# A change to a kernel

A Trainium2 kernel in raw Bass. Each change is traced through the code before it is run; then its result is given, and at the end why.

## The inputs

From the reference program:

~~~python
D_MODEL = 2048
BATCH = 1
SEQ = 256
DEPTH = 1
DEC_BATCH = 8
DEC_SEQ = 4
PAST_LEN = 2048
PAGE_SIZE = 128
N_META = 16
D_CONV = D_MODEL
CONV_W = 3
GLA_HEADS = 4
GLA_DK = D_MODEL // 2 // GLA_HEADS
GLA_DV = D_MODEL // GLA_HEADS
GLA_HK = GLA_HEADS * GLA_DK
GLA_HV = GLA_HEADS * GLA_DV
GATE_RANK = 16
GATE_NORM = 16.0
CHUNK = 64
D_FF = 4 * D_MODEL
ALPHA = (2 * DEPTH) ** 0.25
BETA = (8 * DEPTH) ** -0.25
EPS = 1e-5
SPLITS = (D_CONV, D_CONV, D_CONV, GLA_HK, GLA_HK, GLA_HV, GLA_HV, GATE_RANK, D_MODEL, D_MODEL)
D_IN_PROJ = D_CONV * 3 + GLA_HK * 2 + GLA_HV * 2 + GATE_RANK + D_MODEL * 2
kernel_name = 'gated_conv_gla_hybrid_step'
_drawn_inputs = setup_inputs
def setup_inputs(seed: int = 0) -> dict:
    key = jax.random.key(seed)
    ks = jax.random.split(key, 20)
    f32 = jnp.float32
    n = lambda k, shape, s: jax.random.normal(k, shape, f32) * s
    return {
        'x_prompt': n(ks[0], (BATCH, SEQ, D_MODEL), 1.0),
        'x_sample': n(ks[1], (DEC_BATCH, DEC_SEQ, D_MODEL), 1.0),
        'state_conv': n(ks[2], (DEPTH, DEC_BATCH, CONV_W - 1, D_CONV), 1.0),
        'state_gla': n(ks[3], (DEPTH, DEC_BATCH, GLA_HEADS, GLA_DK, GLA_DV), 1.0),
        'meta': n(ks[4], (N_META, D_MODEL), 1.0),
        'ln_in_w': 1.0 + n(ks[5], (D_MODEL,), 0.02),
        'ln_in_b': n(ks[6], (D_MODEL,), 0.02),
        'w_in': n(ks[7], (DEPTH, D_MODEL, D_IN_PROJ), D_MODEL ** -0.5),
        'conv_w': n(ks[8], (DEPTH, CONV_W, D_CONV), CONV_W ** -0.5),
        'w_a2': n(ks[9], (DEPTH, GATE_RANK, GLA_HK), GATE_RANK ** -0.5),
        'b_a2': n(ks[10], (DEPTH, GLA_HK), 0.1),
        'gn_w': 1.0 + n(ks[11], (DEPTH, GLA_DV), 0.02),
        'w_o': n(ks[12], (DEPTH, D_MODEL, D_MODEL), BETA * D_MODEL ** -0.5),
        'ln1_w': 1.0 + n(ks[13], (DEPTH, D_MODEL), 0.02),
        'ln1_b': n(ks[14], (DEPTH, D_MODEL), 0.02),
        'w1': n(ks[15], (DEPTH, D_MODEL, D_FF), D_MODEL ** -0.5),
        'w2': n(ks[16], (DEPTH, D_FF, D_MODEL), BETA * D_FF ** -0.5),
        'ln2_w': 1.0 + n(ks[17], (DEPTH, D_MODEL), 0.02),
        'ln2_b': n(ks[18], (DEPTH, D_MODEL), 0.02),
    }
def setup_inputs(seed=0):
    import zlib
    import numpy as np
    out = dict(_drawn_inputs(seed))
    spreads = {}
    factors = {'gn_w': 8.0, 'ln1_b': 2.674, 'ln2_w': 2.819, 'ln2_b': 2.841}
    for name, (base, spread) in spreads.items():
        noise = np.random.default_rng([zlib.crc32(name.encode()), seed]).standard_normal(out[name].shape)
        drawn = base * np.exp(spread * noise) if base else spread * noise
        out[name] = __import__('jax').numpy.asarray(drawn.astype(out[name].dtype))
    for name, factor in factors.items():
        out[name] = (out[name] * factor).astype(out[name].dtype)
    return out
~~~

## The kernel

This version passes the check below. Parts that the changes do not touch are left out, as marked.

~~~python
from contextlib import ExitStack
import concourse.bass as bass
from concourse import mybir
F32 = mybir.dt.float32
F32R = mybir.dt.float32r
BF16 = mybir.dt.bfloat16
ALU = mybir.AluOpType
ACT = mybir.ActivationFunctionType
AX_X = mybir.AxisListType.X
P = 128
D = 2048
KT = D // P
META, SEQ = 16, 256
NSEQ, DSEQ = 8, 4
DEC = NSEQ * DSEQ
PROMPT = META + SEQ
T = PROMPT + DEC
N = T - META
HEADS, DK, DV = 4, 256, 512
DT = DK // P
RANK = 16
# ... lines 22 to 26 left out
NB = GW // P
UK = 2
UNITS = KT // UK
SLOTS = 4
HG = 8
CHUNK = 128
BAND = 64
BLOCK = 32
# ... lines 35 to 69 left out
STACK = 2 * BLOCK + RANK
STACKED = [slice(r, r + RANK) for r in (0, BLOCK, 2 * BLOCK)]
def build(nc, x_prompt, x_sample, state_conv, state_gla, meta, ln_in_w, ln_in_b, w_in, conv_w,
# ... lines 73 to 75 left out
    with ExitStack() as ctx:
        scope = [ctx]
        def sb(name, shape, dt=F32):
            return scope[-1].enter_context(nc.sbuf_tensor(name, shape, dt))
        def sem(name):
            return ctx.enter_context(nc.semaphore(name))
# ... lines 82 to 105 left out
        wa2_rows = sb("wa2_rows", [STACK, DK])
        wa2s = sb("wa2s", [STACK, DK], F32R)
# ... lines 108 to 111 left out
        o2_low, o2_sum = sb("o2_low", [O2_W, DV]), sb("o2_sum", [O2_W, DV])
        def phase(alloc):
            with ExitStack() as inner:
                scope.append(inner)
                got = alloc()
                scope.pop()
            return got
        def start_buffers():
            return (sb("xrow", [P, 2, D]), sb("wa1", [P, KT, P]), sb("wa1_parts", [P, KT, WA_W], F32R),
                    sb("a1_low", [RANK, T]), sb("a1_full", [RANK, T]), sb("hf", [P, HF_SLOTS, T]), sb("prow", [P, P]), sb("strow", [P, SM_W]),
                    sb("stats_in", [P, 2, 4, 6]), sb("unused", [P, D // 2]), sb("x_small", [P, D // 2]),
                    sb("row_pairs", [P, P]), sb("sums", [P, 2]), sb("sm_mean", [P, 1]), sb("sm_var", [P, 1]),
# ... lines 124 to 135 stand in the diff
                S=sb("S", [P, DT, DV]), S0=sb("S0", [P, S0_SLOTS, DT, DV]), uD=sb("uD", [P, NB, NSEQ, 6]),
                tails=sb("tails", [P, NB, 18]), ebl=sb("ebl", [P, DT, 11]),
# ... lines 138 to 146 stand in the diff
            return (sb("f_hi", [P, KT, N], F32R), sb("f_lo", [P, KT, N], F32R), sb("stage", [P, NB, N]),
                    sb("pair", [P, 2, NB, N]), sb("diag", [P, 2, NTT, TT]), sb("yrow", [P, NTP, D]),
                    sb("ln_w_row", [P, D]), sb("ln_rows", [2, D]), sb("nb_parts", [P, NTP, 5], F32R),
                    sb("nb_cols", [5, SEQ], F32R), sb("wb_cols", [P, NB, 2]),
                    sb("dev_sum", [P, N]), sb("sq_sum", [P, N]), sb("first_mean", [P, N]),
# ... lines 152 to 157 left out
        f_hi, f_lo, stage, pair, diag, yrow, ln_w_row, ln_rows, nb_parts, nb_cols, wb_cols, \
            dev_sum, sq_sum, first_mean, first_rows, delta, delta_sq, \
            y_small, ln_w_small, ln_b_small, quads, sm_stats, sm_mv, sm_dev, sm_part, sm_neg, sm_total, sm_scale_of, sm_shift = \
            phase(tail_buffers)
# ... lines 162 to 164 left out
        gbank = [ctx.enter_context(nc.psum_tensor(f"gbank{n}", [P, 512], F32)) for n in range(4)]
# ... lines 166 to 172 left out
        g_full = [sem(f"g_full{n}") for n in range(4)]
        g_free = [sem(f"g_free{n}") for n in range(4)]
# ... lines 175 to 201 left out
        wa2_ready = sem("wa2_ready")
        stacks_clear = sem("stacks_clear")
        v2_hi_ready = sem("v2_hi_ready")
        k2_hi_ready = sem("k2_hi_ready")
        last_ready = sem("last_ready")
# ... lines 207 to 232 left out
        cb_used = sem("cb_used")
        ga_used = sem("ga_used")
        silu_ready = sem("silu_ready")
        gated_ready = sem("gated_ready")
        ss_ready = sem("ss_ready")
# ... lines 238 to 243 stand in the diff
        S_final = sem("S_final")
        S_stored = sem("S_stored")
# ... lines 246 to 301 left out
        def g_filled(h, k, use):
            return g_index(h, k, use) + 1
        def g_emptied(h, k, use):
            return g_index(h, k, use) + 1
        def g_available(h, k, use):
            return g_index(h, k, use)
# ... lines 308 to 319 left out
        def split_hi(act, g, i, with_k=None):
# ... lines 321 to 331 left out
            nc.scalar.activation(w_hi[:, s, :, :], raw[:, s, :, :], ACT.Copy).then_inc(hi_ready, 1)
        def split_lo(dve, g, i):
            s = i % SLOTS
            dve.wait_ge(hi_ready, UNITS * g + i + 1)
            nc.vector.tensor_tensor(w_lo[:, s, :, :], raw[:, s, :, :], w_hi[:, s, :, :].bitcast(F32),
                                    ALU.subtract).then_inc(lo_ready, 1)
# ... lines 338 to 464 left out
        def _(pe):
# ... lines 466 to 536 left out
            def level(h, k, c, c0, w, entries, use):
                pe.wait_ge(g_free[k], g_available(h, k, use))
# ... lines 539 to 545 left out
            def block_levels(h, c, entries, use, out):
                pe.wait_ge(g_free[c], g_available(h, c, use))
# ... lines 548 to 555 left out
            def large_levels(c):
                for buf, L in enumerate(LEVELS[4:]):
                    for r in range(0, CHUNK, 2 * L):
                        for d in range(DT):
                            x = lev[:, buf, d, c * CHUNK + r:c * CHUNK + r + 2 * L]
# ... lines 561 to 563 left out
            def state_update(h, use, keys, vals):
                for d in range(DT):
                    pe.wait_ge(g_free[1 + d], g_available(h, 1 + d, use))
                    nc.tensor.matmul(gbank[1 + d][:, :], keys[:, d, :], vals, start=True, stop=True)\
                        .then_inc(g_full[1 + d], 1)
            def seq_read(h, i):
                if i == 0:
                    pe.wait_ge(g_free[3], g_available(h, 3, "o2"))
                    alone(pe)
                s = i % S0_SLOTS
                pe.wait_ge(s0_landed[s], 16 * (len(range(s, NSEQ, S0_SLOTS)) * h + i // S0_SLOTS + 1))
                for d in range(DT):
                    for n in range(NB):
# ... lines 577 to 582 stand in the diff
                for n in range(NB):
                    last = transpose(src[0](n), src[1](n), rows)
                last.then_inc(g_full[k], 1)
            def o_transposed(h, c):
                rows_to_features(h, 0, f"o{c}T", (lambda n: gbank[0][:, n * P:(n + 1) * P],
                                                  lambda n: vtok[:, c, n * P:(n + 1) * P]), P)
            def last_chunk(h):
                half = DV // 2
                def out(q):
                    return gbank[3][64 * q:64 * q + O2_W, P:P + half]
                for q in range(2):
                    nc.tensor.matmul(out(q), att[0:48, 2, 64:64 + O2_W], vtok[0:48, 2, q * half:(q + 1) * half],
                                     start=True, stop=False)
                for d in range(DT):
                    for q in range(2):
                        last = nc.tensor.matmul(out(q), q_dec[:, d, :], S[:, d, q * half:(q + 1) * half],
                                                start=False, stop=(d == DT - 1))
                last.then_inc(g_full[3], 1)
            def sequences(h, j):
                if j not in PIECE_SEQS:
                    return None
                def after(unit):
# ... lines 605 to 611 left out
                    if j == 7:
# ... lines 613 to 620 left out
                        if unit == 5:
                            last_chunk(h)
                        if unit == 6:
                            for d in range(DT):
                                pe.wait_ge(last_ready, h + 1)
                                pe.wait_ge(g_free[1 + d], g_available(h, 1 + d, "s2"))
                                nc.tensor.matmul(gbank[1 + d][:, :], k2[:, d, :], v2[:, :],
                                                 start=True, stop=True).then_inc(g_full[1 + d], 1)
                return after
            def seq_write(h, i):
                pe.wait_ge(kms_ready, NSEQ * h + i + 1)
                state_update(h, f"d{i}", kms[:, i % 2, :, :], vstk[:, :])
            for h in range(HEADS):
                for j in range(HG):
# ... lines 635 to 638 left out
                    if j == 0:
                        pe.wait_ge(wa2_ready, h + 1)
                        pe.wait_ge(a1_ready, 1)
                        for d in range(DT):
                            pe.wait_ge(g_free[d], g_available(h, d, f"z{d}"))
                            nc.tensor.matmul(gbank[d][:, 0:T], wa2s[:, d * P:(d + 1) * P], a1T[:, :],
                                             start=True, stop=True).then_inc(g_full[d], 1)
                    if j == 2:
# ... lines 647 to 651 left out
                        level(h, 2, 2, 2 * CHUNK, 48, [None, 0, 1, 2], "lev_a2").then_inc(g_full[2], 1)
                        pe.wait_ge(qk_pool, 5 * h + 4)
                        pe.wait_ge(g_free[3], g_available(h, 3, "kT"))
# ... lines 655 to 660 left out
                    if j == 3:
                        for c, w in enumerate([CHUNK, CHUNK, 48]):
                            pe.wait_ge(g_free[c], g_available(h, c, f"v{c}"))
# ... lines 664 to 668 left out
                        pe.wait_ge(g_free[3], g_available(h, 3, "vst"))
                        for n in range(NB):
                            last = transpose(gbank[3][0:96, n * P:(n + 1) * P], vst[:, n, :].bitcast(F32), P)
                        last.then_inc(g_full[3], 1)
                    if j == 4:
# ... lines 674 to 677 left out
                        level(h, 2, 2, 2 * CHUNK, 48, [3], "lev_b2")
                        for d in range(DT):
                            last = transpose(gbank[2][0:16, P + d * P:P + (d + 1) * P],
                                             kh[:, d, 2 * CHUNK:PROMPT], P)
                        last.then_inc(g_full[2], 1)
                        pe.wait_ge(qk_pool, 5 * h + 5)
                        pe.wait_ge(g_free[3], g_available(h, 3, "kst"))
                        for d in range(DT):
                            last = transpose(gbank[3][0:96, d * P:(d + 1) * P], kst[:, d, :].bitcast(F32), P)
# ... lines 687 to 704 stand in the diff
            mix_part = lambda i: (f_ready, i // 2 + 1)
            def sums_by_row(out, at, columns):
                for t in range(NTT):
# ... lines 708 to 710 left out
            def first_means():
                pe.wait_ge(first_summed, 1)
                pe.wait_ge(g_free[3], G_END[3])
                nc.tensor.matmul(gbank[3][:, 0:N], ones[:, :], dev_sum[:, :], start=True, stop=True).then_inc(g_full[3], 1)
# ... lines 715 to 787 left out
        def _(act):
# ... lines 789 to 796 left out
            nc.scalar.activation(sm_mean[0:HALVES, :], gbank[3][0:HALVES, 0:1], ACT.Copy).then_inc(sm_var_copied, 1)
# ... lines 798 to 805 left out
            nc.scalar.activation(params[:, :], gbank[0][:, 0:P_ALL], ACT.Copy).then_inc(g_free[0], 1)
# ... lines 807 to 814 left out
            for i in range(UNITS):
# ... lines 816 to 829 left out
                if i == 2:
                    act.wait_ge(wa1_landed, 16)
                    act.wait_ge(const_ready, 1)
                    nc.scalar.activation(wa1_parts[:, :, 0:RANK], wa1[:, :, 0:RANK], ACT.Copy).then_inc(wa1_split, 1)
# ... lines 834 to 838 left out
            nc.scalar.activation(a1_low[:, :], gbank[3][WA_LO:WA_W, 0:T], ACT.Copy).then_inc(a1_low_ready, 1)
# ... lines 840 to 844 left out
            def normalise(h, c, k, use, rows, summed=None):
                o = gbank[k] if summed is None else summed
                act.wait_ge(g_full[k], g_filled(h, k, use))
# ... lines 848 to 850 left out
                if summed is None:
                    act.wait_ge(g_full[2], g_filled(h, 2, f"s{c}"))
# ... lines 853 to 855 left out
            def rows_back(h, k, use, w, skip, at):
                act.wait_ge(g_full[k], g_filled(h, k, use))
                for n in range(NB):
                    last = nc.scalar.activation(onT[:, n, at:at + w - skip], gbank[k][:, n * w + skip:(n + 1) * w],
                                                ACT.Copy, scale=params[:, P_GN + n:P_GN + n + 1])
# ... lines 861 to 869 left out
            def merged_hi(k):
                act.wait_ge(m_ready, HEADS if k == HEADS - 1 else HEADS - 1)
                nc.scalar.activation(f_hi[:, NB * k:NB * (k + 1), :], mix[:, NB * k:NB * (k + 1), :], ACT.Copy)\
                    .then_inc(fhi_ready, 1)
            def head(h, final=False):
                for j in range(HG):
# ... lines 876 to 881 stand in the diff
                            rows_back(h, 0, "o1T", CHUNK, 0, CHUNK - META)
                        if j == 1 and i > SLOTS:
                            exp_level(h, i - SLOTS - 1)
                        if j == 3 and i < 7:
                            lv = i - SLOTS
                            act.wait_ge(dist_ready, 7 * h + 4 + lv + 1)
                            nc.scalar.activation(lev[:, lv, :, 0:2 * CHUNK], lev[:, lv, :, 0:2 * CHUNK], ACT.Exp,
                                                 scale=1.0 / 16).then_inc(exp_ready, 1)
                    for i in range(SLOTS - 1):
                        split_hi(act, g + 1, i, with_k=(h if j == 0 else None))
                        if j == 7 and i == 1:
                            act.wait_ge(g_full[0], g_filled(h, 0, "tail"))
                            nc.scalar.activation(tailrow, gbank[0][0:18, :], ACT.Copy).then_inc(g_free[0], 1)
                        if final and j == 7 and i == 2:
                            merged_hi(0)
                        if j == 7 and i == 1:
                            act.wait_ge(g_full[3], g_filled(h, 3, "o2"))
                            for n in range(NB):
                                nc.scalar.activation(o2_low[0:DEC, n * P:(n + 1) * P],
                                                     gbank[3][DEC * n:DEC * (n + 1), 0:P], ACT.Copy)
# ... lines 902 to 933 left out
                    if j == 6:
                        for n in range(NB):
                            act.wait_ge(bank_full, banks_full(g, n))
                            nc.scalar.activation(Fs[:, n, :], bank[n][:, 0:N], ACT.Sigmoid)
                            nc.scalar.activation(QK[:, n, 0:N], bank[n][:, 0:N], ACT.Copy).then_inc(bank_free[n], 1)
# ... lines 939 to 944 left out
                    if j == 0:
                        for d in range(DT):
                            act.wait_ge(g_full[d], g_filled(h, d, f"z{d}"))
# ... lines 948 to 956 left out
                    if j == 2:
                        act.wait_ge(tail_stored, 32 * h + 1)
                        act.wait_ge(g_full[3], g_filled(h, 3, "kT"))
                        nc.scalar.activation(ktok[:, :, :, :], gbank[3][:, :], ACT.Copy).then_inc(g_free[3], 1)
                    if j == 3:
# ... lines 962 to 968 stand in the diff
                        act.wait_ge(g_full[3], g_filled(h, 3, "vst"))
                        nc.scalar.activation(vstk[:, :], gbank[3][0:96, :], ACT.Copy).then_inc(g_free[3], 1)
                    if j == 4:
                        act.wait_ge(g_full[3], g_filled(h, 3, "kst"))
                        nc.scalar.activation(kstk[:, :, :], gbank[3][0:96, 0:DK], ACT.Copy).then_inc(g_free[3], 1)
                    if j in (5, 6):
                        for i in PIECE_SEQS[j]:
                            store_state(h, i)
                        normalise(h, j - 5, 0, f"o{j - 5}", CHUNK)
                    if j == 7:
                        act.wait_ge(g_free[2], g_emptied(h, 2, "s2"))
                        act.dma_start(gla_prompt[0, 0, bass.ds(h, 1), :, :].rearrange("o (d p) v -> p (o d) v", p=P),
                                      S[:, :, :]).then_inc(S_stored, 16)
# ... lines 982 to 985 left out
                        act.wait_ge(g_full[3], g_filled(h, 3, "o2T"))
# ... lines 987 to 1028 left out
            def affine(i):
# ... lines 1030 to 1041 left out
                nc.scalar.activation(x_hi[:, a:e, META:T], mix[:, a:e, :], ACT.Copy).then_inc(x1hi_ready, 1)
# ... lines 1043 to 1045 left out
            nc.scalar.activation(pair[:, 1, 0, :], gbank[3][:, 0:N], ACT.Copy).then_inc(mean_copied, 1)
# ... lines 1047 to 1063 left out
            def relu_group(g):
                for n in range(NB):
                    act.wait_ge(bank_full, banks_full(g, n))
                    nc.scalar.activation(pair[:, 0, n, :], bank[n][:, 0:N], ACT.Relu).then_inc(bank_free[n], 1)
# ... lines 1068 to 1091 left out
            nc.scalar.activation(nb_cols[:, :], gbank[3][0:5, 0:SEQ], ACT.Copy).then_inc(nb_cols_ready, 1)
# ... lines 1093 to 1100 left out
        def _(dve):
# ... lines 1102 to 1136 left out
            for i in range(UNITS):
                for k in (UK * i, UK * i + 1):
# ... lines 1139 to 1142 left out
                    nc.vector.tensor_tensor(x_lo[:, k, :], hf[:, k % HF_SLOTS, :], x_hi[:, k, :].bitcast(F32),
                                            ALU.subtract).then_inc(x_lo_ready, 1)
                split_lo(dve, 0, i)
                if i == 2:
                    dve.wait_ge(wa1_split, 1)
                    nc.vector.tensor_tensor(wa1_parts[:, :, WA_LO:WA_W], wa1[:, :, 0:RANK],
                                            wa1_parts[:, :, 0:RANK].bitcast(F32), ALU.subtract).then_inc(wa1_split, 1)
# ... lines 1150 to 1153 left out
            nc.vector.tensor_copy(a1T[STACKED[0], :], a1_full[:, :]).then_inc(a1_step, 1)
# ... lines 1155 to 1160 left out
            def distance(h, lv, L, hi):
# ... lines 1162 to 1164 left out
                nc.vector.tensor_tensor(out, b, ref, ALU.subtract).then_inc(dve_step, 1)
# ... lines 1166 to 1170 left out
            def small_levels(h, k, use, rows, w, msk, sums):
                if k > 0:
                    dve.wait_ge(sc1_ready, 3 * h + k)
                dve.wait_ge(g_full[k], g_filled(h, k, use))
# ... lines 1175 to 1180 left out
            def large_levels(h, c):
                if c > 0:
                    dve.wait_ge(att_ready, 3 * h + c)
                dve.wait_ge(g_full[c], g_filled(h, c, f"lev_b{c}"))
                nc.vector.tensor_tensor(att[:, c, :], gbank[c][:, 0:CHUNK], mask[:, 4, :], ALU.mult).then_inc(g_free[c], 1)
# ... lines 1186 to 1190 left out
                last.then_inc(att_ready, 1)
            def seq_state(h, i):
# ... lines 1193 to 1195 left out
                for d in range(DT):
                    dve.wait_ge(g_full[1 + d], g_filled(h, 1 + d, f"d{i}"))
# ... lines 1198 to 1200 left out
            def prompt_state(h, c):
                for d in range(DT):
                    dve.wait_ge(g_full[1 + d], g_filled(h, 1 + d, f"s{c}"))
                    if c == 0:
                        if d == 0:
                            dve.wait_ge(S_stored, 16 * h + 1)
                        nc.vector.tensor_copy(S[:, d, :], gbank[1 + d][:, :]).then_inc(g_free[1 + d], 1)
# ... lines 1208 to 1218 left out
            def head(h, final=False):
# ... lines 1220 to 1224 left out
                for j in range(HG):
                    g = HG * h + j
                    for i in range(UNITS if g == 0 else SLOTS, UNITS):
# ... lines 1228 to 1236 left out
                        if j == 3 and i < 7:
                            lv = 4 + i - SLOTS
                            if i == SLOTS:
                                dve.wait_ge(g_full[3], g_filled(h, 3, "kT"))
# ... lines 1241 to 1243 left out
                            negative(lv - 4, 2 * CHUNK).then_inc(dist_ready, 1)
# ... lines 1245 to 1248 left out
                        if j == 4 and i > SLOTS:
# ... lines 1250 to 1252 left out
                            for n in ([0], [1, 2], [3])[i - SLOTS - 1]:
                                for t in range(CW):
                                    w = params[:, bass.ds(P_CW + KT * t + NB * h + n, 1)]
                                    off = CONV0 + t
                                    y, yd = B[:, n, 0:SEQ], B[:, n, SEQ:N].rearrange("p (i t) -> p i t", t=DSEQ)
# ... lines 1258 to 1265 left out
                                                                              op0=ALU.mult, op1=ALU.add)
                                    if t < CW - 1:
# ... lines 1268 to 1273 stand in the diff
                            nc.vector.tensor_tensor(B[:, :, 0:N], B[:, :, 0:N], V[:, :, 0:N], ALU.mult)\
                                .then_inc(cb_used, 1)
                        if j == 6 and i == SLOTS:
                            dve.wait_ge(bank_free[NB - 1], bank_frees(g - 1))
                            dve.wait_ge(cb_used, h + 1)
                            nc.vector.tensor_tensor(B[:, :, 0:N], B[:, :, 0:N], A[:, :, 0:N], ALU.mult)\
                                .then_inc(ga_used, 1)
                    for i in range(SLOTS):
                        if j == 7 and i == SLOTS - 1:
                            dve.wait_ge(silu_ready, h + 1)
                            dve.wait_ge(bank_free[NB - 1], bank_frees(g))
                            nc.vector.tensor_tensor(QK[:, :, 0:N], QK[:, :, 0:N], A[:, :, 0:N], ALU.mult)\
# ... lines 1286 to 1297 left out
                        if j == 1 and i == 0:
# ... lines 1299 to 1307 left out
                            nc.vector.tensor_tensor(kh[:, :, PROMPT:T].rearrange("p d (c t) -> p d c t", t=DSEQ),
                                                    v[:, :, :, DSEQ - 1:DSEQ].to_broadcast([P, DT, NSEQ, DSEQ]), v,
                                                    ALU.subtract).then_inc(kd_ready, 1)
# ... lines 1311 to 1319 left out
                    if j == 2:
# ... lines 1321 to 1323 left out
                        small_levels(h, 2, "lev_a2", 48, 48, mask2[0:48, 0:4, :], att[0:48, 2, 0:48])
                    if j == 4:
                        for c in range(2):
                            large_levels(h, c)
                        dve.wait_ge(g_full[2], g_filled(h, 2, "lev_b2"))
                        dve.wait_ge(att_ready, 3 * h + 2)
                        link(nc.vector.tensor_tensor(tmpA[0:48, 0:48], gbank[2][0:48, 0:48], mask2[0:48, 4, :], ALU.mult))
                        for at, a, e in ((64, META, 48), (64 + DEC, 0, META)):
                            last = nc.vector.tensor_tensor(att[0:48, 2, at:at + e - a], att[0:48, 2, a:e],
                                                           tmpA[0:48, a:e], ALU.add)
                        last.then_inc(att_ready, 1)
                        dve.wait_ge(stacks_clear, 1)
                        keys = gbank[2][0:META, P:P + DK].rearrange("p (d c) -> p d c", c=P)
                        nc.vector.tensor_copy(k2[STACKED[2], :, :], keys)
                        nc.vector.tensor_copy(k2[STACKED[0], :, :], keys).then_inc(k2_hi_ready, 1)
                        dve.wait_ge(k2_hi_ready, h + 1)
                        nc.vector.tensor_tensor(k2[STACKED[1], :, :], keys, k2[STACKED[0], :, :].bitcast(F32), ALU.subtract)\
                            .then_inc(g_free[2], 1)
                        dve.wait_ge(v2_hi_ready, h + 1)
                        nc.vector.tensor_tensor(v2[STACKED[2], :], vtok[0:META, 2, :], v2[STACKED[0], :].bitcast(F32),
                                                ALU.subtract).then_inc(last_ready, 1)
                    if j in (5, 6):
                        prompt_state(h, j - 5)
                    if j == 7:
                        if final:
                            merged_lo(1)
                        for a, e, of, k in ((0, EARLY, "o1T", 0), (EARLY, N, "o2T", 3)):
# ... lines 1351 to 1353 left out
                            link(nc.vector.tensor_tensor(onT[:, :, a:e], onT[:, :, a:e], QK[:, :, a:e], ALU.mult))
                            last = nc.vector.tensor_tensor(mix[:, bass.ds(NB * h, NB), a:e], onT[:, :, a:e],
# ... lines 1356 to 1370 left out
            def row_stats_of(m, first):
                for t in range(NTP):
                    dve.wait_ge(g_full[t], first(t))
# ... lines 1374 to 1449 left out
            nc.vector.tensor_tensor(var[0:TT, :], var[0:TT, :], delta_sq[0:TT, :], ALU.subtract).then_inc(row_stats, 1)
# ... lines 1451 to 1469 left out
            def first_up():
                for n in range(NB):
# ... lines 1472 to 1479 left out
                    nc.vector.tensor_tensor(z, z, gbank[0][:, 0:N], ALU.mult).then_inc(up0_scaled, 1)
# ... lines 1481 to 1576 left out
            nc.vector.tensor_tensor(nb_parts[:, :, 1], nbias[:, 0:NTP], nb_parts[:, :, 0].bitcast(F32),
                                    ALU.subtract).then_inc(nb_parts_ready, 1)
# ... lines 1579 to 1597 left out
        def _(pool):
            pstep = [0]
            def seq(ins):
                ins.then_inc(pool_seq, 1)
                pstep[0] += 1
                pool.wait_ge(pool_seq, pstep[0])
# ... lines 1604 to 1635 left out
            def split_gate(h):
                pool.wait_ge(wa2h_landed, 16 * len(STACKED) * (h + 1))
                if h > 0:
                    pool.wait_ge(rs_ready, 3 * h)
                alone(pool)
                for rows in STACKED:
                    last = nc.gpsimd.tensor_copy(wa2s[rows, :], wa2_rows[rows, :])
                last.then_inc(wa2_high, 1)
                pool.wait_ge(wa2_high, h + 1)
                nc.gpsimd.tensor_tensor(wa2s[STACKED[2], :], wa2_rows[STACKED[2], :], wa2s[STACKED[2], :].bitcast(F32),
                                        ALU.subtract).then_inc(wa2_ready, 1)
            load_gate(0)
            seq(nc.gpsimd.memset(wa2s[:, :].bitcast(F32), 0.0))
            seq(nc.gpsimd.memset(mask[:, :, :], 0.0))
# ... lines 1650 to 1656 left out
            seq(last)
# ... lines 1658 to 1660 left out
            seq(last)
            for m, L in enumerate(LEVELS):
                last = nc.gpsimd.affine_select(out=rights[m], in_=rights[m], compare_op=ALU.is_ge, fill=0.0, base=L - 1,
                                               pattern=[[2 * L, P // (2 * L)], [0, L]], channel_multiplier=-1)
# ... lines 1665 to 1670 stand in the diff
            for r in range(0, P, BLOCK):
                seq(nc.gpsimd.tensor_copy(block_mask[r:r + BLOCK, :, :], mask[r:r + BLOCK, 0:4, r:r + BLOCK]))
            seq(nc.gpsimd.tensor_tensor(mask[:, 4, :], mask[:, 4, :], mask[:, 5, :], ALU.add))
            seq(nc.gpsimd.tensor_tensor(mask[:, 6, :], mask[:, 6, :], mask[:, 7, :], ALU.add))
            seq(nc.gpsimd.tensor_tensor(mask[:, 4, :], mask[:, 4, :], mask[:, 6, :], ALU.add))
            groups = [segmask[32 * q:32 * q + 32, :] for q in range(3)]
            seq(nc.gpsimd.memset(segmask[:, :], 1.0))
# ... lines 1678 to 1680 left out
            seq(last)
            for rows in groups:
                last = nc.gpsimd.affine_select(out=rows, in_=rows, compare_op=ALU.is_ge, fill=0.0, base=DSEQ - 1,
# ... lines 1684 to 1694 stand in the diff
                per = len(range(s, NSEQ, S0_SLOTS))
                pool.wait_ge(s0_stored[s], 16 * (per * h + i // S0_SLOTS) + 1)
                pool.dma_start(S0[:, s, :, :], state_gla[0, i, bass.ds(h, 1), :, :]
                               .rearrange("o (d p) v -> p (o d) v", p=P)).then_inc(s0_landed[s], 16)
            def select_keys(h, i):
                if i >= 2:
                    pool.wait_ge(g_full[2], g_filled(h, 2, f"d{i - 2}"))
                    alone(pool)
                nc.gpsimd.tensor_scalar(kms[:, i % 2, :, :], kstk[:, :, :], segmask[0:96, i:i + 1], None, ALU.mult)\
                    .then_inc(kms_ready, 1)
            def deviation(h, c, rows):
                pool.wait_ge(ss_ready, 3 * h + c + 1)
                alone(pool)
                nc.gpsimd.tensor_scalar(ms[0:rows, c:c + 1], ss[0:rows, c:c + 1], 1.0 / DV, EPS, ALU.mult, ALU.add)\
# ... lines 1709 to 1711 left out
                    .then_inc(rs_ready, 1)
            for h in range(HEADS):
                if h > 0:
# ... lines 1715 to 1721 stand in the diff
                nc.gpsimd.tensor_copy(ebl[:, :, 2:11], eb[:, :, PROMPT - 1:T:DSEQ]).then_inc(ebl_ready, 1)
                pool.wait_ge(bank_free[NB - 1], bank_frees(HG * h + 1))
                def decay(lv, hi):
                    L = LEVELS[lv]
                    pool.wait_ge(exp_ready, 7 * h + lv + 1)
                    for d in range(DT):
                        x = lev[:, lv % 4, d, 0:hi].rearrange("p (b l) -> p b l", l=2 * L)
                        q = QK[:, d, 0:hi].rearrange("p (b l) -> p b l", l=2 * L)
                        k = QK[:, DT + d, 0:hi].rearrange("p (b l) -> p b l", l=2 * L)
# ... lines 1731 to 1736 left out
                nc.gpsimd.tensor_tensor(kh[:, :, :], kh[:, :, :], QK[:, DT:2 * DT, :], ALU.mult).then_inc(qk_pool, 1)
                nc.gpsimd.tensor_tensor(qh[:, :, :], QK[:, 0:DT, CHUNK:2 * CHUNK], eb[:, :, CHUNK:2 * CHUNK], ALU.mult)\
                    .then_inc(qk_pool, 1)
                nc.gpsimd.tensor_tensor(q_dec[:, :, DEC:O2_W],
                                        QK[:, 0:DT, 2 * CHUNK:PROMPT],
                                        eb[:, :, 2 * CHUNK:PROMPT], ALU.mult).then_inc(qk_pool, 1)
                q = tmpA[:, 0:DT * DEC].rearrange("p (d t) -> p d t", t=DEC)
                nc.gpsimd.tensor_tensor(q, QK[:, 0:DT, PROMPT:T], eb[:, :, PROMPT:T], ALU.mult).then_inc(q_step, 1)
# ... lines 1745 to 1759 left out
                nc.gpsimd.tensor_copy(kst[:, :, 2 * DEC:3 * DEC], kh[:, :, PROMPT:T]).then_inc(pool_head, 1)
                pool.wait_ge(pool_head, h + 1)
                nc.gpsimd.tensor_tensor(kst[:, :, DEC:2 * DEC], kh[:, :, PROMPT:T], kst[:, :, 0:DEC].bitcast(F32),
                                        ALU.subtract).then_inc(qk_pool, 1)
                pool.wait_ge(bank_free[NB - 1], bank_frees(HG * h + 2))
                alone(pool)
                nc.gpsimd.tensor_copy(vst[:, :, 0:DEC], V[:, :, PROMPT:T]).then_inc(vst_ready, 1)
                nc.gpsimd.tensor_copy(vst[:, :, DEC:2 * DEC], V[:, :, PROMPT:T]).then_inc(vst_ready, 1)
                pool.wait_ge(vst_ready, 3 * h + 2)
                nc.gpsimd.tensor_tensor(vst[:, :, 2 * DEC:3 * DEC], V[:, :, PROMPT:T], vst[:, :, 0:DEC].bitcast(F32),
                                        ALU.subtract).then_inc(vst_ready, 1)
# ... lines 1771 to 1782 left out
                pool.wait_ge(g_free[3], g_emptied(h, 3, "kst"))
# ... lines 1784 to 1809 left out
            def deviations(j):
# ... lines 1811 to 1816 left out
                nc.gpsimd.tensor_tensor(pair[:, 0, :, :], block, first_mean[:, None, :].to_broadcast([P, NB, N]),
                                        ALU.subtract).then_inc(dev_ready, 1)
# ... lines 1819 to 1883 left out
            for j in range(NB):
                pool.wait_ge(bank_free[NB - 1], bank_frees(w2_group(LAST_B, j)))
                alone(pool)
                nc.gpsimd.tensor_copy(stage[:, :, DEC * j:DEC * (j + 1)], mix[:, NB * j:NB * (j + 1), SEQ:N])                    .then_inc(sm_columns, 1)
# ... lines 1888 to 1916 left out
~~~

## The check

Each version is built for the chip and then run in the instruction-level simulator with its race detector on. The run must end, and the outputs must be finite and agree with the reference within bounds. A version can fail by a data race, a semaphore race, a deadlock, NaN or inf, wrong values, a read of memory that it has not written, or a refusal by the build. The simulator fills memory that was never written with NaN and refuses most reads of bytes that still belong to an earlier tile.

## Change 1, to the kernel above

~~~diff
--- before.py
+++ after.py
@@ -124,12 +124,17 @@
                     sb("sm_rstd", [P, 1]), sb("sm_bias", [P, 1]))
         (xrow, wa1, wa1_parts, a1_low, a1_full, hf, prow, strow, stats_in, unused, x_small, row_pairs, sums,
          sm_mean, sm_var, sm_rstd, sm_bias) = phase(start_buffers)
-        def head_buffers():
+        def head_first():
             return dict(
                 lev=sb("lev", [P, 4, DT, T]), eb=sb("eb", [P, DT, T]), kh=sb("kh", [P, DT, T]),
                 bT=sb("bT", [P, DT, T]), qh=sb("qh", [P, DT, CHUNK]), prod=sb("prod", [P, 4, CHUNK]),
-                ktok=sb("ktok", [P, 2, DT, P]), kst=sb("kst", [P, DT, 96], F32R), vst=sb("vst", [P, NB, 96], F32R),
-                V=sb("V", [P, NB, T]), F=sb("F", [P, NB, N]), k2=sb("k2", [STACK, DT, P], F32R), v2=sb("v2", [STACK, DV], F32R),
+                ktok=sb("ktok", [P, 2, DT, P]), kst=sb("kst", [P, DT, 96], F32R), vst=sb("vst", [P, NB, 96], F32R))
+        def head_buffers():
+            first = head_first()
+            split = phase(lambda: (sb("v_hi", [P, DV], F32R), sb("v_lo", [P, DV], F32R)))
+            return dict(first, split=split,
+                V=sb("V", [P, NB, T]), k_hi=sb("k_hi", [P, DT, P], F32R), k_lo=sb("k_lo", [P, DT, P], F32R),
+                att_hi=sb("att_hi", [P, CHUNK], F32R), att_lo=sb("att_lo", [P, CHUNK], F32R), F=sb("F", [P, NB, N]), k2=sb("k2", [STACK, DT, P], F32R),
                 kstk=sb("kstk", [96, DT, P]), kms=sb("kms", [96, 2, DT, P], F32R), tmpA=sb("tmpA", [P, CHUNK]),
                 onT=sb("onT", [P, NB, N]), QK=sb("QK", [P, NB, T]), A=sb("A", [P, NB, T]), B=sb("B", [P, NB, T]),
                 vtok=sb("vtok", [P, 3, DV]), vstk=sb("vstk", [96, DV], F32R), att=sb("att", [P, 3, CHUNK]),
@@ -138,9 +143,12 @@
                 ss=sb("ss", [P, 3]), rs=sb("rs", [P, 3]), ms=sb("ms", [P, 3]))
         hb = phase(head_buffers)
         lev, eb, kh, bT, qh, prod, ktok, kst, vst = (hb[k] for k in "lev eb kh bT qh prod ktok kst vst".split())
-        V, Fs, k2, v2, kstk, kms, tmpA, onT, QK = (hb[k] for k in "V F k2 v2 kstk kms tmpA onT QK".split())
+        V, Fs, k2, kstk, kms, tmpA, onT, QK = (hb[k] for k in "V F k2 kstk kms tmpA onT QK".split())
         A, B, vtok, vstk, att, S, S0, uD = (hb[k] for k in "A B vtok vstk att S S0 uD".split())
         tails, ebl, ss, rs, ms = (hb[k] for k in "tails ebl ss rs ms".split())
+        v_hi, v_lo = hb["split"]
+        v2 = v_hi[0:STACK, :]
+        k_hi, k_lo, att_hi, att_lo = (hb[k] for k in "k_hi k_lo att_hi att_lo".split())
         junk = prod[:, :, :].rearrange("p a b -> p (a b)")
         tailrow = ktok[0:18, :, :, :].rearrange("p a b c -> p (a b c)")
         def tail_buffers():
@@ -238,6 +246,8 @@
         ms_ready = sem("ms_ready")
         rs_ready = sem("rs_ready")
         att_ready = sem("att_ready")
+        chunk_hi_ready = sem("chunk_hi_ready")
+        chunk_lo_ready = sem("chunk_lo_ready")
         sc1_ready = sem("sc1_ready")
         s0_landed = [sem(f"s0_landed{s}") for s in range(S0_SLOTS)]
         s0_stored = [sem(f"s0_stored{s}") for s in range(S0_SLOTS)]
@@ -577,6 +587,14 @@
                         nc.tensor.matmul(gbank[3][DEC * n:DEC * (n + 1), 0:P], q_seq[:, d, i, :],
                                          S0[:, s, d, n * P:(n + 1) * P], start=(i == 0 and d == 0),
                                          stop=(i == NSEQ - 1 and d == DT - 1))
+            def three_products(out, keys_hi, keys_lo, first, last):
+                nc.tensor.matmul(out, keys_hi, v_hi[:, :], start=first, stop=False)
+                nc.tensor.matmul(out, keys_hi, v_lo[:, :], start=False, stop=False)
+                return nc.tensor.matmul(out, keys_lo, v_hi[:, :], start=False, stop=last)
+            def chunk_update(h, c):
+                for d in range(DT):
+                    pe.wait_ge(g_free[1 + d], g_available(h, 1 + d, f"s{c}"))
+                    three_products(gbank[1 + d][:, :], k_hi[:, d, :], k_lo[:, d, :], True, True).then_inc(g_full[1 + d], 1)
             def rows_to_features(h, k, use, src, rows):
                 pe.wait_ge(g_free[k], g_available(h, k, use))
                 alone(pe)
@@ -687,18 +705,17 @@
                         last.then_inc(g_full[3], 1)
                     if j == 5:
                         pe.wait_ge(att_ready, 3 * h + 3)
+                        pe.wait_ge(chunk_lo_ready, 2 * h + 1)
                         pe.wait_ge(g_free[0], g_available(h, 0, "o0"))
-                        nc.tensor.matmul(gbank[0][:, :], att[:, 0, :], vtok[:, 0, :], start=True, stop=True)\
-                            .then_inc(g_full[0], 1)
-                        state_update(h, "s0", ktok[:, 0, :, :], vtok[:, 0, :])
+                        three_products(gbank[0][:, :], att_hi[:, :], att_lo[:, :], True, True).then_inc(g_full[0], 1)
+                        chunk_update(h, 0)
                     if j == 6:
                         pe.wait_ge(g_free[0], g_available(h, 0, "o1"))
-                        nc.tensor.matmul(gbank[0][:, :], att[:, 1, :], vtok[:, 1, :], start=True, stop=False)
                         for d in range(DT):
-                            last = nc.tensor.matmul(gbank[0][:, :], qh[:, d, :], S[:, d, :], start=False,
-                                                    stop=(d == DT - 1))
-                        last.then_inc(g_full[0], 1)
-                        state_update(h, "s1", ktok[:, 1, :, :], vtok[:, 1, :])
+                            nc.tensor.matmul(gbank[0][:, :], qh[:, d, :], S[:, d, :], start=(d == 0), stop=False)
+                        pe.wait_ge(chunk_lo_ready, 2 * h + 2)
+                        three_products(gbank[0][:, :], att_hi[:, :], att_lo[:, :], False, True).then_inc(g_full[0], 1)
+                        chunk_update(h, 1)
                     if j == 7:
                         rows_to_features(h, 3, "o2T", (lambda n: gbank[3][:, n * 48:(n + 1) * 48],
                                                        lambda n: o2_low[:, n * P:(n + 1) * P]), 48)
@@ -876,6 +893,16 @@
                     g = HG * h + j
                     for i in range(UNITS if g == 0 else SLOTS, UNITS):
                         split_hi(act, g, i, with_k=(h if j == 1 else None))
+                        if j in (5, 6) and i == SLOTS + 1:
+                            c = j - 5
+                            act.wait_ge(att_ready, 3 * h + 3)
+                            if c == 0:
+                                act.wait_ge(cb_used, h + 1)
+                            else:
+                                act.wait_ge(g_full[2], g_filled(h, 2, "s0"))
+                            nc.scalar.activation(att_hi[:, :], att[:, c, :], ACT.Copy)
+                            nc.scalar.activation(v_hi[:, :], vtok[:, c, :], ACT.Copy)
+                            nc.scalar.activation(k_hi[:, :, :], ktok[:, c, :, :], ACT.Copy).then_inc(chunk_hi_ready, 1)
                         if j == 7 and i == SLOTS + 1:
                             rows_back(h, 0, "o0T", CHUNK, META, 0)
                         if j == 7 and i == SLOTS + 3:
@@ -962,7 +989,6 @@
                         for c, w in enumerate([CHUNK, CHUNK, 48]):
                             act.wait_ge(g_full[c], g_filled(h, c, f"v{c}"))
                             if c == 2:
-                                act.wait_ge(stacks_clear, 1)
                                 nc.scalar.activation(v2[STACKED[0], :], gbank[c][0:META, :], ACT.Copy)
                                 nc.scalar.activation(v2[STACKED[1], :], gbank[c][0:META, :], ACT.Copy).then_inc(v2_hi_ready, 1)
                             nc.scalar.activation(vtok[0:w, c, :], gbank[c][0:w, :], ACT.Copy).then_inc(g_free[c], 1)
@@ -1268,6 +1294,13 @@
                                         link(last)
                                     elif n == NB - 1:
                                         last.then_inc(conv_done, 1)
+                        if j in (5, 6) and i == SLOTS + 2:
+                            c = j - 5
+                            dve.wait_ge(chunk_hi_ready, 2 * h + c + 1)
+                            nc.vector.tensor_tensor(att_lo[:, :], att[:, c, :], att_hi[:, :].bitcast(F32), ALU.subtract)
+                            nc.vector.tensor_tensor(v_lo[:, :], vtok[:, c, :], v_hi[:, :].bitcast(F32), ALU.subtract)
+                            nc.vector.tensor_tensor(k_lo[:, :, :], ktok[:, c, :, :], k_hi[:, :, :].bitcast(F32), ALU.subtract)\
+                                .then_inc(chunk_lo_ready, 1)
                         if j == 5 and i == SLOTS:
                             dve.wait_ge(bank_free[NB - 1], bank_frees(g - 1))
                             dve.wait_ge(conv_done, h + 1)
@@ -1665,6 +1698,8 @@
             seq(last)
             for started in (*s0_stored, S_stored, tail_stored):
                 pool.sem_inc(started, 1)
+            split_gate(0)
+            pool.wait_ge(wa2_ready, 1)
             pool.wait_ge(x_lo_ready, KT)
             seq(nc.gpsimd.tensor_copy(mask2[0:48, :, :], mask[0:48, 0:5, 0:48]))
             seq(nc.gpsimd.memset(mask2[0:48, 3:5, META:48], 0.0))
@@ -1684,11 +1719,12 @@
                                                pattern=[[DSEQ, NSEQ]], channel_multiplier=-1)
             last.then_inc(masks_ready, 1)
             pool.wait_ge(masks_ready, 1)
+            split_gate(0)
+            pool.wait_ge(wa2_ready, 1)
             pool.wait_ge(x_lo_ready, KT)
             pool.wait_ge(const_ready, 1)
             pool.wait_ge(g_free[3], 1)
-            seq(nc.gpsimd.memset(k2[:, :, :].bitcast(F32), 0.0))
-            nc.gpsimd.memset(v2[:, :].bitcast(F32), 0.0).then_inc(stacks_clear, 1)
+            nc.gpsimd.memset(k2[:, :, :].bitcast(F32), 0.0).then_inc(stacks_clear, 1)
             pool.wait_ge(stacks_clear, 1)
             def load_state(h, i):
                 s = i % S0_SLOTS
@@ -1715,7 +1751,8 @@
                     load_gate(h)
                 for i in range(S0_SLOTS):
                     load_state(h, i)
-                split_gate(h)
+                if h > 0:
+                    split_gate(h)
                 pool.wait_ge(eb_ready, h + 1)
                 alone(pool)
                 nc.gpsimd.tensor_copy(ebl[:, :, 0:2], eb[:, :, CHUNK - 1:2 * CHUNK:CHUNK])
~~~

### Trace

1. The hunks, in order.
 - Allocation: `head_first` takes `lev` to `vst`. `split` (`v_hi`, `v_lo`) is made through `phase`. `V`, `k_hi`, `k_lo`, `att_hi`, `att_lo` follow, and the separate `v2` goes.
 - Names: `v2 = v_hi[0:STACK, :]`.
 - Semaphores: `chunk_hi_ready` and `chunk_lo_ready` are new.
 - PE: `three_products` and `chunk_update` are added, and j == 5 and j == 6 use them on banks 0, 1 and 2.
 - Act: high parts at j 5 and 6, unit SLOTS + 1. The `stacks_clear` wait at j == 3 goes.
 - DVE: low parts at j 5 and 6, unit SLOTS + 2.
 - Pool: `split_gate(0)` plus a wait is added in two places, the memset of `v2` goes, and the call in the head loop runs only for h > 0.

2. Where do `v_hi` and `v_lo` lie? `phase` opens an inner ExitStack, allocates on it, and closes it on return, so the space is handed back. The next `sb` in `head_buffers` is `V`. `v_hi` and `v_lo` take 512 * 4 = 2048 bytes each, 4096 in all. With NB = 4 (DV / P), `V` takes 4 * 304 * 4 = 4864 bytes. So both lie under `V`: `v_hi` covers `V[:, 0, :]` (1216 bytes) and the first 832 bytes of `V[:, 1, :]`. This looks intended, since Act waits `cb_used` before writing `v_hi` for chunk 0.

3. `v2` is now rows 0 to 79 of `v_hi`, and therefore of `V` too. With STACKED = 0:16, 32:48, 64:80, is `V` dead when `v2` is first written? At j == 3, c == 2, Act writes `v2[STACKED[0], :]` and `v2[STACKED[1], :]` after `g_full[2]` for `v2`. DVE writes `v2[STACKED[2], :]` at j == 4. The product `B[:, :, 0:N] * V[:, :, 0:N]` with `cb_used` runs at j == 5, i == SLOTS, later on DVE. It reads token-major rows in place of V features. The convolution branch is wrong in 48 partitions of each head, on every schedule.

4. Is Pool's read of `V` ordered before Act's write? Pool copies `V[:, :, PROMPT:T]` to `vst` after `bank_frees(HG * h + 2)`. Those are columns 272 to 303, and block n = 0 lies inside `v_hi`. Among Act's printed waits before the `v2` write are `kT` and `v{c}`. PE's printed wait on Pool before `kT` is `qk_pool` 5h + 4, and the vst copies come after the fifth increment. Lines 664 to 668 are not shown, but nothing printed holds Act for `vst_ready`. This is a possible race of Pool against Act.

5. Does `v2` survive until its use? PE's `s2` matmul in j == 7, unit 6, reads `k2[:, d, :]` and `v2[:, :]`. Before that, Act writes all of `v_hi` with `vtok[:, 0, :]` and then `vtok[:, 1, :]`. PE passed `chunk_lo_ready` 2h + 2 at j == 6, so the second write is complete. The last 16 prompt rows' contribution is therefore computed from chunk 1's values. The final state S is wrong as well.

6. Now the two Pool hunks. Are they one insertion or two? One stands after `pool.sem_inc(started, 1)`, before the mask2 work. The other stands after `pool.wait_ge(masks_ready, 1)`. Both are at the same level, outside any function, so `split_gate(0)` runs twice.
 Call 1: `wa2_high` becomes 1, the wait for 1 is a true one, the subtract raises `wa2_ready` to 1, and Pool waits for it.
 Call 2: the copies raise `wa2_high` to 2, but `pool.wait_ge(wa2_high, h + 1)` is a wait for 1, already met. The subtract reads `wa2s[STACKED[2], :]`, which the copy immediately before it wrote, with no wait. The kernel puts `seq` or a wait between every such Pool pair. The Trainium skill's GPSIMD page says completion does not hold back the next Pool instruction, and it names cross-core reads as the measured stale case. Here each core reads its own partitions, so silicon may be right, but the detector has no edge between the two.
 `wa2_ready` ends at 2.

7. What does the count do in head 1? PE waits `pe.wait_ge(wa2_ready, h + 1)`, that is 2, before the z matmuls. That was met during set-up. Pool's `split_gate(1)` waits `rs_ready` 3 and then overwrites `wa2s`, raising `wa2_ready` to 3 only after its subtract. PE's remaining waits there are `a1_ready` 1 and `g_free[d]`, whose earlier uses come from Act, DVE and PE work of head 0. Neither requires Pool's `split_gate(1)`. So the PE read of `wa2s` and the Pool write are unordered, and PE may take head 0's gate weights. Heads 2 and 3 are one short likewise: PE waits 3 and 4 while Pool delivers 4 and 5. In `split_gate(1)`, `wa2_high` 2 is also already met. `load_gate` is not shown.

8. Is head 0's PE read safe from call 2? PE waits `wa2_ready` 1, met by call 1, and `a1_ready`. `a1_ready` comes from PE, Act and DVE work; the printed lines show no Pool wait that puts call 2 before it. Call 2 rewrites `wa2s` with the same figures, but passes through an unsubtracted STACKED[2]. One more unordered pair.

9. The chunk handshakes themselves. For c = 0, Act waits `att_ready` 3h + 3 and `cb_used` h + 1. DVE raises `cb_used` at i == SLOTS, before its own wait on `chunk_hi_ready` at SLOTS + 2, so there is no cycle. PE waits `chunk_lo_ready` 2h + 1. For c = 1, Act waits `g_full[2]` of `s0`. That is the last PE reader of chunk 0's parts, since `chunk_update` issues d = 1 last and matmuls finish in order. `att_lo` and the others are then rewritten behind `chunk_hi_ready` 2h + 2. These hold.

10. The j == 6 group: qh × S with `start=(d == 0)`, then three products with first False and last True. One group is open in bank 0, with start on its first matmul, so accumulation is sound. Operands: `k_hi`, `v_hi` and `att_hi` are float32r pairs, written at that dtype by Act and DVE.

11. Dropping the memset of `v2`: its gap rows 16 to 31 and 48 to 63 hold `vtok` values by the time of `s2`, and meet zero rows of `k2`. They are finite, so no NaN arises. The `k2` memset still precedes DVE's writes through `stacks_clear`.

12. Weighing. Two wrong-value faults are certain: `v2` over live `V`, and `v_hi` over live `v2`. The second would show when outputs are compared. The doubled `split_gate(0)` leaves every wait on `wa2_ready` from head 1 one short, so PE's reads and Pool's writes of `wa2s` have no order. Its second call also has a Pool read behind an already satisfied wait, during set-up. The detector would meet these while the run is going, before any comparison. The forecast is a data race on `wa2s`, with wrong values as the runner-up.

Verdict before the run: it fails with a data race (chance of passing: 2 in 100).

### Result

The version failed with a data race.

~~~text
RaceCondition: Single-core race (core 0)
WRITE(wa2s) without proper synchronization with prior op READ(wa2s) which is PE instruction #301, but this WRITE is only synchronized with PE instructions through #238.
Prior Instruction I-2162 :  PE Matmult wait:S[g_free0]>=7 out=[dt.float32@gbank0_set:[[512, 128], [1, 304]]] in=[dt.float32r@a1T_set:[[304, 80], [1, 304]], dt.float32r@wa2s_set:[[256, 80], [1, 128]]] start_tensor_calc=True stop_tensor_calc=True tile_size=(128, 128) tile_position=(0, 0)  update:S[g_full0]++1
Current Instruction I-22890 :  PL TensorCopy out=[dt.float32r@wa2s_set:[[256, 16], [1, 256]]] in=[dt.float32@wa2_rows_set:[[256, 16], [1, 256]]] 
~~~

## Trying a fix

Step 8 found it. The TensorCopy on `wa2s` is likely the repeated `split_gate(0)`, unordered after PE #301, whose `wa2_ready` wait the first call met; Pool knows PE only through #238. One call must go. Steps 3 and 5 show `v2` needs its own storage, restored too.

~~~diff
--- before.py
+++ after.py
@@ -131,9 +131,10 @@
                 ktok=sb("ktok", [P, 2, DT, P]), kst=sb("kst", [P, DT, 96], F32R), vst=sb("vst", [P, NB, 96], F32R))
         def head_buffers():
+            keys = phase(lambda: (sb("k_hi", [P, DT, P], F32R), sb("k_lo", [P, DT, P], F32R),
+                                  sb("att_hi", [P, CHUNK], F32R), sb("att_lo", [P, CHUNK], F32R)))
             first = head_first()
             split = phase(lambda: (sb("v_hi", [P, DV], F32R), sb("v_lo", [P, DV], F32R)))
-            return dict(first, split=split,
-                V=sb("V", [P, NB, T]), k_hi=sb("k_hi", [P, DT, P], F32R), k_lo=sb("k_lo", [P, DT, P], F32R),
-                att_hi=sb("att_hi", [P, CHUNK], F32R), att_lo=sb("att_lo", [P, CHUNK], F32R), F=sb("F", [P, NB, N]), k2=sb("k2", [STACK, DT, P], F32R),
+            return dict(first, split=split, keys=keys,
+                V=sb("V", [P, NB, T]), F=sb("F", [P, NB, N]), k2=sb("k2", [STACK, DT, P], F32R), v2=sb("v2", [STACK, DV], F32R),
                 kstk=sb("kstk", [96, DT, P]), kms=sb("kms", [96, 2, DT, P], F32R), tmpA=sb("tmpA", [P, CHUNK]),
                 onT=sb("onT", [P, NB, N]), QK=sb("QK", [P, NB, T]), A=sb("A", [P, NB, T]), B=sb("B", [P, NB, T]),
@@ -148,6 +149,6 @@
         tails, ebl, ss, rs, ms = (hb[k] for k in "tails ebl ss rs ms".split())
         v_hi, v_lo = hb["split"]
-        v2 = v_hi[0:STACK, :]
-        k_hi, k_lo, att_hi, att_lo = (hb[k] for k in "k_hi k_lo att_hi att_lo".split())
+        v2 = hb["v2"]
+        k_hi, k_lo, att_hi, att_lo = hb["keys"]
         junk = prod[:, :, :].rearrange("p a b -> p (a b)")
         tailrow = ktok[0:18, :, :, :].rearrange("p a b c -> p (a b c)")
@@ -990,4 +991,5 @@
                             act.wait_ge(g_full[c], g_filled(h, c, f"v{c}"))
                             if c == 2:
+                                act.wait_ge(stacks_clear, 1)
                                 nc.scalar.activation(v2[STACKED[0], :], gbank[c][0:META, :], ACT.Copy)
                                 nc.scalar.activation(v2[STACKED[1], :], gbank[c][0:META, :], ACT.Copy).then_inc(v2_hi_ready, 1)
@@ -1720,10 +1722,9 @@
             last.then_inc(masks_ready, 1)
             pool.wait_ge(masks_ready, 1)
-            split_gate(0)
-            pool.wait_ge(wa2_ready, 1)
             pool.wait_ge(x_lo_ready, KT)
             pool.wait_ge(const_ready, 1)
             pool.wait_ge(g_free[3], 1)
-            nc.gpsimd.memset(k2[:, :, :].bitcast(F32), 0.0).then_inc(stacks_clear, 1)
+            seq(nc.gpsimd.memset(k2[:, :, :].bitcast(F32), 0.0))
+            nc.gpsimd.memset(v2[:, :].bitcast(F32), 0.0).then_inc(stacks_clear, 1)
             pool.wait_ge(stacks_clear, 1)
             def load_state(h, i):
~~~

One early `split_gate(0)` gives `wa2_ready` one count per head again. A separate, cleared `v2` survives to `s2`. To pay for it, the 3072 bytes of `k_hi`, `k_lo`, `att_hi` and `att_lo` move under `lev`, so the total returns to the passing kernel's. `att_ready` puts their writes after the last printed reads of `lev`, and `s1` completes before the next head reuses it. The risk is a left-out use of `lev` or `V`. Passing is likelier than not. Chance of passing: 75 in 100.

The patched version passed the check.

The run confirms that one `split_gate(0)` passes together with the separate `v2` and the new place under `lev`; no hunk was run alone, and no chip ran it. Deleting the second call cures the race. No overlap of the change is undone except that of `v2`, whose memset and wait return. Placing buffers under `lev` rested partly on left-out lines. The try leans on step 3 as well as 5, but only step 5 shows that `v2` is lost.

## Why change 1 failed

The rule is the message's: a write needs an order after earlier reads of the same bytes by another engine. The skill's overview likewise says that the engines are independent and synchronise only through semaphores. Before the change each head split its gate once, and PE's `pe.wait_ge(wa2_ready, h + 1)` waited for that split.

The head follows from a count. The read waits `g_free0` >= 7, and the printed uses of bank 0 in one head are already eight (`z0`, `v0`, `lev_b0`, `o0`, `o1`, `tail`, `o0T`, `o1T`), so it is head 0's. `split_gate(1)` first waits `rs_ready` 3, whose chain runs through head 0's PE work after the z matmuls, so the write is the second call's.

A chip could be harmed. The rewrite leaves rows `STACKED[2]` unsubtracted for a while, and the surplus count lets PE pass head 1's `wa2_ready` wait before `split_gate(1)`. No chip run shows either.

The trace in hindsight. The forecast was right. Steps 6 and 8 decided it, and step 8 is the reported pair, though step 12 stressed the count "from head 1" instead. Step 3 goes too far. The product with `cb_used` first waits `bank_frees(g - 1)`, the release of group 4's banks, and the reference keeps the convolution's inputs apart from the GLA values. So `V` is most likely refilled from group 4, in left-out lines, after Act's writes to `v2`. The refill would then destroy Act's rows of `v2`, and the printed lines do not show that the convolution branch is wrong in all 48 partitions. The wrong values of step 5 follow from the code, but no run reached that comparison.

The failing run leaves open the Pool read after Pool write inside the second call (step 6): the reported write is a copy, so it does not test that pair. The head 1 pair of step 7 and the possible race of step 4 were not reached. Steps 4 and 7 rested partly on left-out lines. The patched version removes the second call and gives `v2` its own storage, so its pass says nothing about these separately.

To carry over. When a call that increments a semaphore is moved or inserted, check that it runs as often as the waits on that semaphore count, and that each rewrite of a buffer is ordered after the reads already released. Here the duplicate both rewrote a buffer that its consumer was already released to read and left every later `h + 1` wait one short.
